# A change to a kernel

A Trainium2 kernel in Tile for eight cores. Each change is traced through the code before it is run; then its result is given, and at the end why.

## The inputs

From the reference program:

~~~python
D_MODEL = 1024
BATCH = 1
SEQ = 256
DEPTH = 2
GRID_W = 64
NA_HEADS = 8
NA_HEAD_DIM = 64
NA_WIDTH = NA_HEADS * NA_HEAD_DIM
NA_KH_MAX = 8
NA_KW = 16
FN_GROUPS = 8
FN_GROUP_DIM = 64
FN_WIDTH = FN_GROUPS * FN_GROUP_DIM
LRU_BLOCKS = 8
LRU_BLOCK_DIM = 64
LRU_WIDTH = LRU_BLOCKS * LRU_BLOCK_DIM
LRU_C = 8.0
CONV_W = 4
CONV_PAD_LEFT = 2
N_BRANCH = 3
BRANCH_WIDTH = 512
SPLITS = [NA_WIDTH, 2 * NA_WIDTH, 3 * NA_WIDTH, 3 * NA_WIDTH + FN_WIDTH,
          3 * NA_WIDTH + FN_WIDTH + LRU_WIDTH, 3 * NA_WIDTH + FN_WIDTH + 2 * LRU_WIDTH]
IN_COLS = 3 * NA_WIDTH + FN_WIDTH + 2 * LRU_WIDTH + N_BRANCH * D_MODEL
D_FF = 3 * D_MODEL
N_EXPERTS = 8
TOP_K = 2
D_FF_EXPERT = D_FF // TOP_K
N_DENSE = (DEPTH + 1) // 2
N_MOE = DEPTH // 2
RMS_EPS = 1e-6
kernel_name = 'hybrid_na_fnet_rglru_moe_encoder'
_drawn_inputs = setup_float32
def setup_float32(seed: int = 0) -> dict:
    key = jax.random.key(0)
    ks = jax.random.split(key, 24)
    f32 = jnp.float32
    def nrm(kk, shape, scale):
        return jax.random.normal(kk, shape, f32) * scale
    a_c = jax.random.uniform(ks[11], (DEPTH, 2, LRU_WIDTH), f32, 0.9, 0.999)
    a_base = a_c ** (1.0 / LRU_C)
    lru_lambda = jnp.log(a_base) - jnp.log1p(-a_base)
    return {
        'x': nrm(ks[0], (BATCH, SEQ, D_MODEL), 1.0),
        'norm_mix_g': 1.0 + nrm(ks[1], (DEPTH, D_MODEL), 0.02),
        'w_in': nrm(ks[2], (DEPTH, D_MODEL, IN_COLS), D_MODEL ** -0.5),
        'b_in': nrm(ks[3], (DEPTH, IN_COLS), 0.02),
        'na_rpb': nrm(ks[4], (DEPTH, NA_HEADS, 2 * NA_KH_MAX - 1, 2 * NA_KW - 1), 0.02),
        'conv_w': nrm(ks[5], (DEPTH, CONV_W, LRU_WIDTH), CONV_W ** -0.5),
        'conv_b': nrm(ks[6], (DEPTH, LRU_WIDTH), 0.02),
        'lru_wa': nrm(ks[7], (DEPTH, 2, LRU_BLOCKS, LRU_BLOCK_DIM, LRU_BLOCK_DIM), LRU_BLOCK_DIM ** -0.5),
        'lru_ba': nrm(ks[8], (DEPTH, 2, LRU_WIDTH), 0.02),
        'lru_wx': nrm(ks[9], (DEPTH, 2, LRU_BLOCKS, LRU_BLOCK_DIM, LRU_BLOCK_DIM), LRU_BLOCK_DIM ** -0.5),
        'lru_bx': nrm(ks[10], (DEPTH, 2, LRU_WIDTH), 0.02),
        'lru_lambda': lru_lambda,
        'w_branch': nrm(ks[12], (DEPTH, N_BRANCH, BRANCH_WIDTH, D_MODEL), BRANCH_WIDTH ** -0.5),
        'w_out': nrm(ks[13], (DEPTH, D_MODEL, D_MODEL), D_MODEL ** -0.5),
        'norm_ffn_g': 1.0 + nrm(ks[14], (DEPTH, D_MODEL), 0.02),
        'ffn_w_gu': nrm(ks[15], (N_DENSE, D_MODEL, 2 * D_FF), D_MODEL ** -0.5),
        'ffn_w_down': nrm(ks[16], (N_DENSE, D_FF, D_MODEL), D_FF ** -0.5),
        'router_w': nrm(ks[17], (N_MOE, D_MODEL, N_EXPERTS), D_MODEL ** -0.5),
        'moe_w_gu': nrm(ks[18], (N_MOE, N_EXPERTS, D_MODEL, 2 * D_FF_EXPERT), D_MODEL ** -0.5),
        'moe_w_down': nrm(ks[19], (N_MOE, N_EXPERTS, D_FF_EXPERT, D_MODEL), D_FF_EXPERT ** -0.5),
        'final_g': 1.0 + nrm(ks[20], (D_MODEL,), 0.02),
    }
def setup_float32(seed=0):
    import zlib
    import numpy as np
    out = dict(_drawn_inputs(seed))
    spreads = {}
    factors = {'na_rpb': 14.599, 'lru_ba': 26.001, 'lru_bx': 7.631, 'final_g': 8.692}
    for name, (base, spread) in spreads.items():
        noise = np.random.default_rng([zlib.crc32(name.encode()), seed]).standard_normal(out[name].shape)
        drawn = base * np.exp(spread * noise) if base else spread * noise
        out[name] = __import__('jax').numpy.asarray(drawn.astype(out[name].dtype))
    for name, factor in factors.items():
        out[name] = (out[name] * factor).astype(out[name].dtype)
    return out
def setup_inputs():
    return {k: jnp.asarray(v).astype(jnp.bfloat16) for k, v in setup_float32(0).items()}
~~~

## The kernel

This version passes the check below. Parts that the changes do not touch are left out, as marked.

~~~python
import contextlib
import numpy as np
import concourse.bass as bass
from concourse import mybir
BF = mybir.dt.bfloat16
F16 = mybir.dt.float16
F32 = mybir.dt.float32
ALU = mybir.AluOpType
AF = mybir.ActivationFunctionType
RG = [list(range(8))]
ALL = ("core_a", "core_b", "hbm")
CAP = 96
def input_shard_spec():
    return {
        "na_rpb": (None, ALL, None, None),
        "conv_w": (None, None, ALL),
        "conv_b": (None, ALL),
        "lru_wa": (None, None, ALL, None, None),
        "lru_wx": (None, None, ALL, None, None),
        "lru_ba": (None, None, ALL),
        "lru_bx": (None, None, ALL),
        "lru_lambda": (None, None, ALL),
# ... lines 23 to 28 left out
def _tables():
# ... lines 30 to 63 left out
    t["oh"] = oh
    return t
def kernel(tc, ins, outs):
    nc = tc.nc
    out = outs[0]
    T = _tables()
    dr = {k: nc.inline_tensor(v, name="tbl_" + k) for k, v in T.items()}
    pid = nc.partition_id()
    with contextlib.ExitStack() as es:
# ... lines 73 to 77 left out
        def W(shape, dt, name, tag=None):
            return wp.tile(shape, dt, name=name, tag=tag or name)
        def S(shape, dt, name, bufs=1, tag=None):
            return ap.tile(shape, dt, name=name, tag=tag or name, bufs=bufs)
        def PS(shape=(128, 512), dt=F32):
            return pp.tile(list(shape), dt, name="bank", tag="bank")
        es.enter_context(tc.manual_schedule(engines={mybir.EngineType.PE, mybir.EngineType.Pool}))
        sy, sc, ve, po, pe = nc.sync, nc.scalar, nc.vector, nc.gpsimd, nc.tensor
        def after(dma, inst):
            tc.add_manual_dep(dma.ins, inst.ins.name,
                              mybir.DependencyInfo(mybir.DependencyClass.Sync, mybir.DependencyReason.DATA))
        ident = W([128, 128], F16, "ident")
        xt = S([128, 2, 1024], BF, "xt", tag="rcv")
        for h in range(2):
            sy.dma_start(out=xt[:, h], in_=ins["x"][0, h * 128:h * 128 + 128, :])
        sc.dma_start(out=ident[:], in_=dr["id"][:, :])
        gn = W([128, 2, 8], BF, "gn")
        sc.dma_start(out=gn[:], in_=ins["norm_mix_g"].rearrange("l (p s) -> p l s", s=8))
        wa = [W([128, 8, 7, 64], BF, f"wa{l}") for l in range(2)]
        wg = [W([128, 8, 3, 128], BF, f"wg{l}") for l in range(2)]
        wb, wo = {}, {}
        SEG = {"q": 0, "k": 1, "v": 2, "uf": 3, "ux": 4, "ug": 5}
        PLACE = [("ux", 0), ("q", 2), ("uf", 3), ("k", 4), ("ug", 5), ("v", 6)]
        win = [ins["w_in"][l].rearrange("(p s) c -> p s c", s=8) for l in range(2)]
        def load_wa(l, nm):
            pl = dict(PLACE)[nm]
            return sy.dma_start(out=wa[l][:, :, pl, :], in_=win[l][:, :, bass.ds(pid * 64 + SEG[nm] * 512, 64)])
        def load_wg(l, k):
            return sy.dma_start(out=wg[l][:, :, k, :], in_=win[l][:, :, bass.ds(pid * 128 + 3072 + k * 1024, 128)])
        def load_wb(l):
            wb[l] = W([128, 3, 4, 128], BF, f"wb{l}", tag="wb")
            return sy.dma_start(out=wb[l][:], in_=ins["w_branch"][l].rearrange("k (p s) c -> p k s c", s=4))
        def load_wo(l):
            wo[l] = W([128, 8, 128], BF, f"wo{l}", tag="wo")
            return sy.dma_start(out=wo[l][:], in_=ins["w_out"][l].rearrange("(p s) c -> p s c", s=8))
        cw = W([128, 2, 4], BF, "cw")
        cb = W([128, 2], BF, "cb")
        for h in range(2):
            po.dma_start(out=cw[h * 64:h * 64 + 64], in_=ins["conv_w"].rearrange("l t d -> d l t"))
        braw = W([128, 2, 2, 64], BF, "braw")
        for j, nm in enumerate(("lru_wa", "lru_wx")):
            po.dma_start(out=braw[:, j], in_=ins[nm].rearrange("l a o c d -> (a o c) l d"))
        lrp = W([128, 3, 2], BF, "lrp")
        for j, nm in enumerate(("lru_lambda", "lru_ba", "lru_bx")):
            po.dma_start(out=lrp[:, j, :], in_=ins[nm].rearrange("l a d -> (a d) l"))
        brow = W([1, 2, 6, 64], BF, "brow")
        load_wa(0, "ux")
        sy.dma_start(out=brow[:, 0], in_=ins["b_in"][0:1, 0:3072].rearrange("o (g r) -> o g r", g=6)[:, :, bass.ds(pid * 64, 64)])
        for nm in ("q", "uf", "k", "ug", "v"):
            load_wa(0, nm)
        c16 = W([128, 576], F16, "c16")
# ... lines 129 to 133 left out
        rb = W([128, 2, 6, 64], BF, "rb")
        rpt = ins["na_rpb"][0, 0, :, :].tensor
        def load_rb(l):
            return [sy.dma_start(out=rb[h * 64:h * 64 + 64, l], in_=bass.AP(rpt, l * 465 + (5 - h) * 31 - 48, [[1, 64], [31, 6], [1, 64]]))
                    for h in range(2)]
        load_rb(0)
# ... lines 140 to 144 left out
        xo = W([128, 2, 128], BF, "xo")
        sy.dma_start(out=xo[:], in_=ins["x"][0].rearrange("(h p) d -> p h d", p=128)[:, :, bass.ds(pid * 128, 128)])
        load_wo(0)
        gor = W([128, 2, 2], BF, "gor")
        for j, nm in enumerate(("norm_ffn_g", "norm_mix_g")):
            sy.dma_start(out=gor[:, j, :], in_=ins[nm].rearrange("l (k q) -> q l k", q=128)[:, :, bass.ds(pid, 1)].rearrange("q l k -> q (l k)"))
        bgr = W([128, 2, 3], BF, "bgr")
        for l in range(2):
            sy.dma_start(out=bgr[:, l, :], in_=ins["b_in"][l, bass.ds(pid * 128 + 3072, 2176)].rearrange("(k q) -> q k", q=128)[:, 0:17:8])
        fgu = W([128, 8, 2, 384], BF, "fgu")
        v = ins["ffn_w_gu"][0].rearrange("(p s) c -> p s c", s=8)
        fdn = W([128, 8, 3, 128], BF, "fdn")
        fdv = ins["ffn_w_down"][0].rearrange("(r p i) c -> p r i c", r=8, i=3)
        late = [lambda hf=hf, j=j: sy.dma_start(out=fgu[:, 4 * hf:4 * hf + 4, j, :], in_=v[:, 4 * hf:4 * hf + 4, bass.ds(pid * 384 + j * 3072, 384)])
                for hf in range(2) for j in range(2)]
        late += [lambda q=q: sy.dma_start(out=fdn[:, 2 * q:2 * q + 2], in_=fdv[:, 2 * q:2 * q + 2]) for q in range(4)]
        mgu = W([128, 8, 3072], BF, "mgu")
        mgv = ins["moe_w_gu"][0, 0].rearrange("(p s) c -> p s c", s=8)
        mdv = ins["moe_w_down"][0, 0].rearrange("(i p) c -> p i c", p=128)
        c32 = W([128, 416], F32, "c32")
        iota, grp = c32[:, 0:288], c32[:, 288:416]
# ... lines 166 to 168 left out
        def mgu_load(m, q, b):
            o = b * 1536 + m * 256
            return lambda: sy.dma_start(out=mgu[:, q * 4:q * 4 + 4, o:o + 256], in_=mgv[:, q * 4:q * 4 + 4, o:o + 256])
        late += [lambda nm=nm: load_wa(1, nm) for nm in ("ux", "q", "uf", "k", "ug", "v")]
        late += [lambda: sy.dma_start(out=brow[:, 1], in_=ins["b_in"][1:2, 0:3072].rearrange("o (g r) -> o g r", g=6)[:, :, bass.ds(pid * 64, 64)])]
        late += [lambda h=h: sy.dma_start(out=rb[h * 64:h * 64 + 64, 1], in_=bass.AP(rpt, 465 + (5 - h) * 31 - 48, [[1, 64], [31, 6], [1, 64]])) for h in range(2)]
        late += [lambda k=k: load_wg(1, k) for k in range(3)]
        late += [lambda: load_wb(1), lambda: load_wo(1)]
        late += [lambda: sy.dma_start(out=c32[:], in_=dr["c32"][:, :]),
                 lambda: sy.dma_start(out=oh[:].rearrange("p a b -> p (a b)"), in_=dr["oh"][bass.ds(pid, 1)].rearrange("o p e -> (o p) e")),
                 lambda: sy.dma_start(out=rw[:], in_=ins["router_w"][0].rearrange("(p s) e -> p s e", s=8))]
        late += [mgu_load(m, q, b) for m in range(6) for q in range(2) for b in range(2)]
        mdn = []
        def mdn_load(i):
            def go():
                if i == 0:
                    t = [W([128, 6, 1024], BF, "mdna", tag="fgu"), W([128, 3, 1024], BF, "mdnb", tag="fdn"), W([128, 3, 1024], BF, "mdnc", tag="wg0")]
                    mdn.extend([t[0][:, i] for i in range(6)] + [t[1][:, i] for i in range(3)] + [t[2][:, i] for i in range(3)])
                return sy.dma_start(out=mdn[i], in_=mdv[:, i, :])
            return go
        late += [mdn_load(i) for i in range(12)]
        late += [lambda g=g: sy.dma_start(out=fg[g * 32:g * 32 + 32, :], in_=ins["final_g"][g * 256:g * 256 + 256].rearrange("(o c) -> o c", o=1).to_broadcast([32, 256])) for g in range(4)]
        def release(n, inst):
            for _ in range(n):
                if late:
                    after(late.pop(0)(), inst)
# ... lines 195 to 204 left out
        gnf = W([128, 8], F32, "gnf")
        ve.tensor_copy(gnf[:], gn[:, 0, :])
        uxp = S([128, 259], F16, "uxp")
        ve.memset(uxp[:], 0.0)
        uxb = W([128, 2, 259], F16, "uxb")
        ve.memset(uxb[:], 0.0)
        bd = W([128, 2, 2, 128], BF, "bd")
        ve.memset(bd[:], 0.0)
        def behind(second, first):
            tc.add_manual_dep(second.ins, first.ins.name,
                              mybir.DependencyInfo(mybir.DependencyClass.NoSync, mybir.DependencyReason.DATA))
        turn = [0]
        def bcast(*jobs):
            turn[0] += 1
            with tc.collective(replica_groups=RG, shared_outs=[j[0] for j in jobs], sems=len(jobs), stream=("even", "odd")[turn[0] % 2]) as cc:
                incs = []
                for i, (dst, src, pattern, sizes, form) in enumerate(jobs):
                    incs.append(cc.remote_dma_broadcast_einops(dst, src, remote_sem=cc.sems[i], sizes=sizes, **{form: pattern}))
                for i, j in enumerate(jobs):
                    cc.wait_inc(cc.sems[i], incs[i], acquire=[j[0]])
        def r_cols(ssum):
            ms = S([128, 2], F32, "ms")
            ims = ve.tensor_scalar(ms[:], ssum, 1.0 / 1024, 1e-6, ALU.mult, ALU.add)
            rc = S([128, 2], F32, "rc")
            po.tensor_tensor(rc[:], ms[:], half[:], ALU.pow)
            return ms, rc, ims
        def r_diag(ms, rc, want_rms):
            dr_ = S([128, 2, 128], F32, "dr")
            for h in range(2):
                ve.tensor_scalar(dr_[:, h, :], ident[:], rc[:, h:h + 1], None, ALU.mult)
            if not want_rms:
                return dr_, None
            rm_ = S([128, 2], F32, "rmsc")
            ve.tensor_tensor(rm_[:], ms[:], rc[:], ALU.mult)
            dm = S([128, 2, 128], F16, "dm")
            for h in range(2):
                ve.tensor_scalar(dm[:, h, :], ident[:], rm_[:, h:h + 1], None, ALU.mult)
            return dr_, dm
        def r_spread(dr_):
            pr = PS()
            pe.matmul(pr[:, 0:256], ones32[:], dr_[:].rearrange("p a b -> p (a b)"), start=True, stop=True)
            r = S([128, 256], F32, "r")
            sc.activation(r[:], pr[:, 0:256], AF.Copy)
            return pr, r
        def residual(pds, hown, gcol, n, mm, meanwhile=None):
            hn = S([128, 256], F32, "hown", bufs=2)
            sso = S([128, 2], F32, "sso")
            xg = S([128, 2, 8, 128], F16, "xg", bufs=2)
            pss = PS()
            jobs = []
            sqs = []
            for t in range(2):
                mm(t)
                tok = slice(t * 128, t * 128 + 128)
                ve.scalar_tensor_tensor(hn[:, tok], pds[t][:, 0:128], 0.5, hown[:, tok], ALU.mult, ALU.add)
                x16 = S([128, 128], F16, f"x16{t}", bufs=2)
                ve.tensor_scalar(x16[:], hn[:, tok], gcol, None, ALU.mult)
                sq = S([128, 128], BF, f"sqo{t}")
                sc.activation(sq[:], hn[:, tok], AF.Square)
                sqs.append(sq)
                jobs.append((xg[:, t], x16[:], "R (d s) f -> S (R d) s f", {"s": 8}, "repeat"))
            fill(x16[:], 2, 128)
            for t in range(2):
                pe.matmul(pss[:, t:t + 1], sqs[t][:], ones[:, 0:1], start=True, stop=True)
            release(n, ve.tensor_copy(sso[:], pss[:, 0:2]))
            ssa = S([128, 8, 2], F32, "ssa")
            jobs.append((ssa[:], sso[:], "R p f -> S p R f", None, "repeat"))
            bcast(*jobs)
            if meanwhile is not None:
                meanwhile()
                fill(x16[:], 6, 128)
            else:
                fill(x16[:], 12, 128)
            ssum = S([128, 2], F32, "ssum")
            ve.tensor_reduce(ssum[:], ssa[:].rearrange("p r h -> p h r"), axis=mybir.AxisListType.X, op=ALU.add)
            return xg, ssum, hn
        scrap = pw.tile([128, 512], F32, name="scrap")
        def fill(src, n, w=256):
            for _ in range(n):
                pe.matmul(scrap[:, 0:w], ident[0:src.shape[0], :], src, start=True, stop=True)
        def mixer(l, xg, rcs, st, gcol, n0, n1, n2, n3, hook):
            w = wa[l]
            ms, rc, _ = rcs
            def half(ps, c0, t, stop=False):
                for s in range(8):
                    lh = w[:, s, c0:c0 + 2, :].rearrange("p a b -> p (a b)")
                    i_ = pe.matmul(ps[:, t * 128:t * 128 + 128], lh, xg[:, t, s, :], start=(t == 0 and s == 0), stop=(stop and t == 1 and s == 7))
                return i_
            def whole(ps, c0, stop=False):
                for s in range(8):
                    lh = w[:, s, c0:c0 + 2, :].rearrange("p a b -> p (a b)")
                    i_ = pe.matmul(ps[:, 0:256], lh, xg[:, :, s, :], start=(s == 0), stop=(stop and s == 7))
                return i_
            def close(ps, c0):
                lh = brep[:, l, c0:c0 + 2, :].rearrange("p a b -> p (a b)")
                for h in range(2):
                    pe.matmul(ps[:, h * 128:h * 128 + 128], lh, dm[:, h, :], start=False, stop=(h == 1))
            def value(h):
                for s in range(8):
                    pe.matmul(pv[:, h, 0:64], xg[:, h, s, :], w[:, s, 6, :], start=(s == 0), stop=(s == 7))
            p3 = PS()
            pc = PS()
            release(n0, whole(p3, 0, True) if l == 0 else half(p3, 0, 0))
            def conv(src, first):
                for t in range(4):
                    pe.matmul(pc[:, 0:256], dg[:, l, t, :], src[:, t:t + 256], start=(first and t == 0), stop=(not first and t == 3))
            if l == 0:
                drd, dm = rr0
                pr, r = r_spread(drd)
                hook(0)
                ve.tensor_tensor(uxp[0:64, 2:258], p3[0:64, 0:256], r[0:64], ALU.mult)
                ve.tensor_tensor(uxp[64:128, 256:0:-1], p3[64:128, 0:256], r[64:128], ALU.mult)
                p1 = PS()
                whole(p1, 2)
                close(p1, 2)
                conv(uxb[:, 0], True)
                p2 = PS()
                whole(p2, 4)
                close(p2, 4)
                conv(uxp, False)
                pv = PS((128, 2, 256))
                value(0)
                value(1)
            else:
                p1 = PS()
                half(p1, 2, 0)
                pv = PS((128, 2, 256))
                value(0)
                half(p3, 0, 1, True)
                p3s = S([128, 256], F32, "p3s")
                sc.activation(p3s[:], p3[:, 0:256], AF.Copy)
                conv(uxb[:, 1], True)
                drd, dm = r_diag(ms, rc, True)
                pr, r = r_spread(drd)
                half(p1, 2, 1)
                close(p1, 2)
# ... lines 341 to 347 left out
            vt = S([128, 2, 64], F16, "vt")
            for h in range(2):
                sc.activation(vt[:, h, :], pv[:, h, 0:64], AF.Copy, scale=rc[:, h:h + 1])
            qf = S([128, 256], F16, "qf")
            ve.tensor_tensor(qf[:], p1[:, 0:256], r[:], ALU.mult)
            c = S([128, 256], F16, "c")
            ve.tensor_scalar(c[:], pc[:, 0:256], cbf[:, l:l + 1], None, ALU.add)
            kg = S([128, 256], F16, "kg")
            ve.tensor_tensor(kg[:], p2[:, 0:256], r[:], ALU.mult)
            prr = PS((128, 2, 256))
            for j in range(2):
                pe.matmul(prr[:, j, :], bd[:, j, l, :], c[:], start=True, stop=True)
            u = kg[64:128, :]
            u2 = S([128, 256], F32, "u2")
            po.tensor_tensor(u2[64:128], u, u, ALU.mult)
            po.tensor_scalar(u2[64:128], u2[64:128], 0.044715, 1.0, ALU.mult, ALU.add)
            tr = S([128, 256], F32, "tr")
            sc.activation(tr[:], prr[:, 0, :], AF.Tanh, scale=0.5, bias=lbh[:, 1, l:l + 1])
            a = S([128, 256], F32, "a")
            sc.activation(a[:], tr[:], AF.Exp, scale=nsp4[:, l:l + 1], bias=nsp4[:, l:l + 1])
            a2 = S([128, 256], F32, "a2")
            po.tensor_tensor(a2[:], a[:], a[:], ALU.mult)
            po.tensor_tensor(u2[64:128], u2[64:128], u, ALU.mult)
            hook(1)
            pS = PS((128, 2, 256))
            for qt in range(2):
                pe.matmul(pS[:, qt, :], qf[0:64, qt * 128:qt * 128 + 128], kg[0:64, :], start=True, stop=True)
            sm = S([128, 2, 256], F32, "sm")
            mx = S([128, 2], F32, "mx")
            for qt in range(2):
                j = 2 - 2 * qt
                ve.tensor_tensor_reduce(sm[:, qt, :], pS[:, qt, :], bias8[:, l, j:j + 4, :].rearrange("p a b -> p (a b)"), 1.0, -3e38, ALU.add, ALU.max, mx[:, qt:qt + 1])
            nm = S([128, 2], F32, "nm")
            pr_ = S([128, 2, 256], F16, "pr_")
            sums = S([128, 2], F32, "sums")
            for qt in range(2):
                inm = ve.tensor_scalar(nm[:, qt:qt + 1], mx[:, qt:qt + 1], -0.125, None, ALU.mult)
                iex = sc.activation(pr_[:, qt, :], sm[:, qt, :], AF.Exp, scale=0.125, bias=nm[:, qt:qt + 1], accum_out=sums[:, qt:qt + 1])
            th = S([128, 256], F32, "th")
            behind(sc.activation(th[:], tr[:], AF.Tanh, scale=sp4[:, l:l + 1], bias=sp4[:, l:l + 1]), iex)
            om = S([128, 256], F32, "om")
            behind(ve.scalar_tensor_tensor(om[:], a2[:], 1.0, th[:], ALU.add, ALU.mult), inm)
            ve.memset(om[:, 0:1], 1.0)
            ti = S([128, 256], F32, "ti")
            behind(sc.activation(ti[:], prr[:, 1, :], AF.Tanh, scale=0.5, bias=lbh[:, 2, l:l + 1]), iex)
            tg = S([128, 256], F32, "tg")
            behind(sc.activation(tg[64:128], u2[64:128], AF.Tanh, scale=0.7978845608028654), iex)
            mul = S([128, 256], F32, "mul")
            sc.activation(mul[:], om[:], AF.Sqrt, scale=0.25)
            pA = PS((128, 2, 256))
            for h in range(2):
                pe.matmul(pA[:, h, 0:128], qf[64:128, h * 128:h * 128 + 128], cds[64:128, :], start=True, stop=True)
            fa = S([128, 2, 128], F16, "fa")
            sc.activation(fa[:], pA[:, :, 0:128], AF.Copy)
            yab = S([64, 2, 256], F16, "yab")
            gs = S([128, 3, 256], F32, "gs")
            def gate(k):
                pg = PS()
                for s in range(8):
                    pe.matmul(pg[:, 0:256], wg[l][:, s, k, :], xg[:, :, s, :], start=(s == 0), stop=(s == 7))
                ve.tensor_tensor(gs[:, k, :], pg[:, 0:256], r[:], ALU.mult)
            gate(0)
            ve.reciprocal(sums[:], sums[:])
            p16 = S([128, 2, 256], F16, "p16")
            for qt in range(2):
                ve.tensor_scalar(p16[:, qt, :], pr_[:, qt, :], sums[:, qt:qt + 1], None, ALU.mult)
            gate(1)
            ic = S([128, 256], F32, "ic")
            ve.scalar_tensor_tensor(ic[:], ti[:], 1.0, c[:], ALU.add, ALU.mult)
            pB = PS()
            n = 0
            for h in range(2):
                for j in range(2):
                    pe.matmul(pB[0:64, 0:256], fa[:, h, j * 64:j * 64 + 64], seq[:, j, h, :], start=(n == 0), stop=(n == 3))
                    n += 1
            sc.activation(yab[:, 1, :], pB[0:64, 0:256], AF.Copy)
            pT = PS((128, 2, 256), F16)
            for qt in range(2):
                for kt in range(2):
                    pe.transpose(pT[:, kt, qt * 128:qt * 128 + 128], p16[:, qt, kt * 128:kt * 128 + 128], ident[:])
            pTs = S([128, 2, 256], F16, "pTs")
            ve.tensor_copy(pTs[:], pT[:])
            py = PS()
            for kt in range(2):
                pe.matmul(py[0:64, 0:256], vt[:, kt, :], pTs[:, kt, :], start=(kt == 0), stop=(kt == 1))
            gl = S([128, 256], F32, "gl")
            ve.scalar_tensor_tensor(gl[64:128], tg[64:128], 1.0, u, ALU.add, ALU.mult)
            ve.tensor_scalar(yab[:, 0, :], py[0:64, 0:256], bv[:, l:l + 1], None, ALU.add)
            bt = S([128, 256], F32, "bt")
            ve.tensor_tensor(bt[:], mul[:], ic[:], ALU.mult)
            hs = S([128, 256], F16, "hs")
            ve.tensor_tensor_scan(hs[:], a[:], bt[:], 0.0, ALU.mult, ALU.add)
            pH = PS()
            pe.matmul(pH[64:128, 0:256], ii[:, 0, :], hs[:], start=True, stop=False)
            pe.matmul(pH[64:128, 0:256], ii[:, 1, :], hs[:, ::-1], start=False, stop=True)
            yc = S([128, 256], F16, "yc")
            release(n1, ve.tensor_tensor(yc[64:128], pH[64:128, 0:256], gl[64:128], ALU.mult))
            gate(2)
            hook(2)
            yAB = S([128, 4, 2, 256], F16, "yAB")
            yC = S([128, 4, 256], F16, "yC")
            bcast((yAB[:], yab[:], "R (d s) b f -> S (R d) s b f", {"s": 4}, "repeat"),
                  (yC[:], yc[64:128], "R (d s) f -> S (R d) s f", {"s": 4}, "repeat"))
            gt = S([128, 3, 256], F16, "gt")
            for k in range(3):
                sc.activation(gt[:, k, :], gs[:, k, :], AF.Tanh, scale=0.5, bias=bgh[:, l, k:k + 1])
            fill(hs[:], 4 * l)
            pk = [PS((128, 4, 128)) for t in range(2)]
            pk2 = PS((128, 4, 128))
            mall = S([128, 2, 8, 128], F16, "mall")
            m = S([128, 2, 3, 128], F16, "m")
            def branch(t, k):
                for s in range(4):
                    rhs = yC[:, s, t * 128:t * 128 + 128] if k == 2 else yAB[:, s, k, t * 128:t * 128 + 128]
                    dst = pk2[:, t, :] if k == 2 else pk[t][:, k, :]
                    pe.matmul(dst, wb[l][:, k, s, :], rhs, start=(s == 0), stop=(s == 3))
            for t in range(2):
                tok = slice(t * 128, t * 128 + 128)
                branch(t, 0)
                branch(t, 1)
                ve.scalar_tensor_tensor(m[:, t, 0:2], gt[:, 0:2, tok], 1.0, pk[t][:, 0:2, :], ALU.add, ALU.mult)
                im = ve.tensor_tensor(m[:, t, 0, :], m[:, t, 0, :], m[:, t, 1, :], ALU.add)
            fill(hs[:], 2)
            jobs = []
            for t in range(2):
                tok = slice(t * 128, t * 128 + 128)
                branch(t, 2)
                behind(ve.scalar_tensor_tensor(m[:, t, 2], gt[:, 2, tok], 1.0, pk2[:, t, :], ALU.add, ALU.mult), im)
                im = ve.tensor_tensor(m[:, t, 0, :], m[:, t, 0, :], m[:, t, 2, :], ALU.add)
                jobs.append((mall[:, t], m[:, t, 0, :], "R (d s) f -> S (R d) s f", {"s": 8}, "repeat"))
            release(n2, im)
            bcast(*jobs)
            fill(m[:, 0, 0, :], 20, 128)
            pds = [PS() for t in range(2)]
            def mm(t):
                for s in range(8):
                    pe.matmul(pds[t][:, 0:128], wo[l][:, s, :], mall[:, t, s, :], start=(s == 0), stop=(s == 7))
            return residual(pds, st["hown"], gcol(), n3, mm)
        ssum = S([128, 2], F32, "ssum")
        sqj = S([128, 1024], BF, "sqj", tag="part")
        for h in range(2):
            isq = sc.activation(sqj[:], xt[:, h, :], AF.Square, accum_out=ssum[:, h:h + 1])
        rcs0 = r_cols(ssum[:])
        xg = S([128, 2, 8, 128], F16, "xg", bufs=2)
        def spin(n):
            for _ in range(n):
                pe.matmul(scrap[:, 0:128], ones[:], ones[:], start=True, stop=True)
        spin(24)
        SB = ((0, 1, 2), (3, 4, 5), (6, 7))
        pxs = [PS((128, 4, 2, 128), BF) for _ in SB]
        for h in range(2):
            for px, ss_ in zip(pxs, SB):
                for k, s in enumerate(ss_):
                    pe.transpose(px[:, k, h, :], xt[:, h, s:1024:8], identb[:])
        spin(12)
        for b, (px, ss_) in enumerate(zip(pxs, SB)):
            for k, s in enumerate(ss_):
                if b == 2:
                    behind(sc.activation(xg[:, :, s, :], px[:, k], AF.Copy, scale=gnf[:, s:s + 1]), isq)
                else:
                    ie = ve.tensor_scalar(xg[:, :, s, :], px[:, k], gnf[:, s:s + 1], None, ALU.mult)
                    if b:
                        behind(ie, rcs0[2])
        rr0 = r_diag(rcs0[0], rcs0[1], True)
        cwf = W([128, 2, 4], F16, "cwf")
        po.tensor_copy(cwf[0:64], cw[0:64])
        po.tensor_copy(cwf[64:128], cw[64:128, :, ::-1])
        dg = W([128, 2, 4, 128], F16, "dg")
        def make_dg(l):
            return ve.tensor_tensor(dg[:, l], ident[:].rearrange("p (o c) -> p o c", o=1).to_broadcast([128, 4, 128]),
                                    cwf[:, l, :].rearrange("p (t o) -> p t o", o=1).to_broadcast([128, 4, 128]), ALU.mult)
        ve.tensor_copy(wa[0][:, :, 1, :], wa[0][:, :, 0, :])
        behind(make_dg(0), rcs0[2])
        for a in range(2):
            po.tensor_copy(bd[a * 64:a * 64 + 64, :, :, a * 64:a * 64 + 64], braw[a * 64:a * 64 + 64])
        cbf = W([128, 2], F32, "cbf")
        lbh = W([128, 3, 2], F32, "lbh")
        po.tensor_scalar(lbh[:], lrp[:], 0.5, None, ALU.mult)
        bgh = W([128, 2, 3], F32, "bgh")
        lf = W([128, 2], F32, "lf")
        neg = W([128, 2], F32, "neg")
        ab = W([128, 2], F32, "ab")
        sp4 = W([128, 2], F32, "sp4")
        nsp4 = W([128, 2], F32, "nsp4")
        sv = W([128, 2], F32, "sv")
        def softplus_head():
            behind(ve.tensor_copy(lf[:], lrp[:, 0, :]), rcs0[2])
            ve.tensor_scalar(neg[:], lf[:], -1.0, None, ALU.mult)
            ve.tensor_tensor(ab[:], lf[:], neg[:], ALU.min)
            ve.tensor_scalar(sp4[:], neg[:], 0.0, 4.0, ALU.max, ALU.mult)
            ew = W([128, 2], F32, "ew")
            sc.activation(ew[:], ab[:], AF.Exp)
            den = W([128, 2], F32, "den")
            po.tensor_scalar(den[:], ew[:], 2.0, None, ALU.add)
            return ew, den
        def softplus_tail(ew, den):
            ve.reciprocal(den[:], den[:])
            po.tensor_tensor(sv[:], ew[:], den[:], ALU.mult)
            s2 = W([128, 2], F32, "s2")
            po.tensor_tensor(s2[:], sv[:], sv[:], ALU.mult)
            poly = W([128, 2], F32, "poly")
            po.tensor_scalar(poly[:], s2[:], 1.0 / 15, 1.0 / 13, ALU.mult, ALU.add)
            for cc in (11, 9, 7, 5, 3, 1):
                po.tensor_tensor(poly[:], poly[:], s2[:], ALU.mult)
                po.tensor_scalar(poly[:], poly[:], 1.0 / cc, None, ALU.add)
            po.tensor_tensor(poly[:], poly[:], sv[:], ALU.mult)
            po.tensor_scalar(poly[:], poly[:], 8.0, None, ALU.mult)
            po.tensor_tensor(sp4[:], sp4[:], poly[:], ALU.add)
            po.tensor_scalar(nsp4[:], sp4[:], -1.0, None, ALU.mult)
        brep = W([128, 2, 7, 64], BF, "brep")
        bias8 = W([128, 2, 6, 64], F32, "bias8")
        bv = W([64, 2], F32, "bv")
        def prep_bias(l):
            pbx = PS()
            for h in range(2):
                pe.matmul(pbx[h * 64:h * 64 + 64, 0:1], brow[0:1, l, SEG["ux"], :], ones[0:1, 0:1], start=True, stop=True)
            pe.matmul(pbx[0:64, 1:2], brow[0:1, l, SEG["v"], :], ones[0:1, 0:1], start=True, stop=True)
            pb = PS()
            for nm, pl in PLACE + [("ux", 1)]:
                pe.matmul(pb[:, pl * 64:pl * 64 + 64], ones[0:1, :], brow[0:1, l, SEG[nm], :], start=True, stop=True)
            sc.activation(brep[:, l].rearrange("p a b -> p (a b)"), pb[:, 0:448], AF.Copy)
            bux = S([128, 1], F32, "bux")
            ve.tensor_copy(bux[:], pbx[:, 0:1])
            ve.tensor_copy(bv[:, l:l + 1], pbx[0:64, 1:2])
            for lo, hi, o in ((0, 64, 2), (64, 128, 1)):
                ve.tensor_scalar(uxb[lo:hi, l, o:o + 256], row1[lo:hi], bux[lo:hi], None, ALU.mult)
        def prep_rpb(l):
            prb = PS((128, 8, 64))
            pe.matmul(prb[:, 0:6, :].rearrange("p a b -> p (a b)"), flip, rb[:, l].rearrange("p a b -> p (a b)"), start=True, stop=True)
            ve.scalar_tensor_tensor(bias8[:, l], prb[:, 0:6, :], 8.0, msk[:].rearrange("p (o c) -> p o c", o=1).to_broadcast([128, 6, 64]), ALU.mult, ALU.add)
        st = {}
        gow = W([128, 2, 2], F32, "gow")
        def hook0(i):
            if i == 0:
                prep_bias(0)
                ed = softplus_head()
                for h in range(2):
                    po.dma_start(out=cb[h * 64:h * 64 + 64], in_=ins["conv_b"].rearrange("l d -> d l"))
                softplus_tail(*ed)
                po.tensor_copy(cbf[:], cb[:])
            elif i == 1:
                prep_rpb(0)
            else:
                hown = S([128, 256], F32, "hown", bufs=2)
                px = PS((128, 4, 256), BF)
                for h in range(2):
                    pe.transpose(px[:, 0, h * 128:h * 128 + 128], xo[:, h, :], identb[:])
                ve.tensor_copy(hown[:], px[:, 0, :])
                po.tensor_copy(gow[:], gor[:])
                po.tensor_scalar(bgh[:], bgr[:], 0.5, None, ALU.mult)
                st["hown"] = hown
        xg, ssum, hown = mixer(0, xg, rcs0, st, lambda: gow[:, 0, 0:1], 5, 3, 2, 7, hook0)
        ms, rc, _ = r_cols(ssum[:])
        acts = []
        jobs = []
        for i in range(3):
            pgu = PS((128, 2, 256))
# ... lines 605 to 616 left out
            ve.tensor_tensor(gu[:], pgu[:], r[:].rearrange("p (o c) -> p o c", o=1).to_broadcast([128, 2, 256]), ALU.mult)
            tg = S([128, 256], F16, "tgf", bufs=2)
            sc.activation(tg[:], gu[:, 0, :], AF.Tanh, scale=0.5)
            gg = S([128, 256], F16, "gg", bufs=2)
            ve.scalar_tensor_tensor(gg[:], tg[:], 1.0, gu[:, 0, :], ALU.add, ALU.mult)
            act = S([128, 256], F16, f"act{i}")
            im = ve.tensor_tensor(act[:], gg[:], gu[:, 1, :], ALU.mult)
            aall = S([128, 8, 256], F16, f"aall{i}", tag=("part", "rcv", "mall")[i])
            acts.append(aall)
            jobs.append((aall[:], act[:], "R p f -> S p R f", None, "repeat"))
        release(2, im)
        bcast(*jobs)
        pds = [PS() for t in range(2)]
        for i in range(2):
# ... lines 631 to 633 left out
        def mm(t):
            for s in range(8):
                pe.matmul(pds[t][:, 0:128], fdn[:, s, 2, :], acts[2][:, s, t * 128:t * 128 + 128], start=False, stop=(s == 7))
        def next_layer():
            behind(make_dg(1), im)
            behind(ve.tensor_copy(wa[1][:, :, 1, :], wa[1][:, :, 0, :]), im)
            prep_bias(1)
            prep_rpb(1)
# ... lines 642 to 651 left out
        ve.tensor_copy(lg[:], pl[:, :, 0:8])
        xtok = S([128, 2, 8, 128], F16, "xtok", tag="yAB")
        for h in range(2):
            pt = PS((128, 8, 128), F16)
            for s in range(8):
                pe.transpose(pt[:, s, :], xg[:, h, s, :], ident[:])
            sc.activation(xtok[:, h], pt[:], AF.Copy)
        fill(xg[:, 0, 0:2, :].rearrange("p a b -> p (a b)"), 10)
        m8 = S([128, 2, 8], F32, "m8")
        for h in range(2):
# ... lines 662 to 664 left out
        own = S([128, 2], F32, "own")
        ve.tensor_reduce(own[:], lo[:], axis=mybir.AxisListType.X, op=ALU.add)
        mk = S([128, 2], F16, "mk")
        ve.tensor_tensor(mk[:], own[:], m8[:, :, 1], ALU.is_ge)
# ... lines 669 to 673 left out
        pe.matmul(ppos[:, 2:3], ones[:], mk[:, 1:2], start=False, stop=True)
        fill(xg[:, 0, 0:2, :].rearrange("p a b -> p (a b)"), 10)
        pos = S([128, 2], F32, "pos")
        ve.tensor_copy(pos[:], ppos[:, 0:2])
# ... lines 678 to 682 left out
        def combine():
            ve.tensor_scalar(d[:], own[:], 2.0, None, ALU.mult)
            ve.tensor_tensor(d[:], d[:], m8[:, :, 0], ALU.subtract)
            ve.tensor_tensor(d[:], d[:], m8[:, :, 1], ALU.subtract)
            ve.tensor_tensor(d[:], d[:], rc[:], ALU.mult)
            sc.activation(d[:], d[:], AF.Tanh, scale=0.5)
            ve.tensor_scalar(d[:], d[:], 0.25, 0.25, ALU.mult, ALU.add)
            ve.tensor_tensor(d[:], d[:], mk[:], ALU.mult)
# ... lines 691 to 706 left out
        def scatter_matrix(c0, tag="pct"):
            pcw = S([128, 2, CAP], F16, "pcw")
            ppc = PS((128, 1024), F16)
            for h in range(2):
                ve.tensor_scalar(pcw[:, h, :], iota[:, c0:c0 + CAP], pos[:, h:h + 1], d[:, h:h + 1], ALU.is_equal, ALU.mult)
                pe.transpose(ppc[0:CAP, h * 128:h * 128 + 128], pcw[:, h, :], ident[:])
            pct = S([128, 256], F16, "pct", tag=tag)
            ve.tensor_copy(pct[0:CAP], ppc[0:CAP, 0:256])
            return pct
# ... lines 716 to 758 left out
        def put_copy(e, h, pq):
            if h:
                sc.activation(parts_all[:, e, h, :], pq[:], AF.Copy)
            else:
                ve.tensor_copy(parts_all[:, e, h, :], pq[:])
        pz = PS()
        ET = mybir.EngineType
        n_own = nc.values_load(cnt[0:1, 0:1], engines=[ET.PE, ET.Activation, ET.DVE, ET.Pool, ET.SP], min_val=0, max_val=256)
        def put_add(e, h, pq):
            ve.tensor_tensor(parts_all[:, e, h, :], pq[:], parts_all[:, e, h, :], ALU.add)
# ... lines 769 to 800 left out
~~~

## The check

Each version is built for the chip and then run in the instruction-level simulator with its race detector on. The run must end, and the outputs must be finite and agree with the reference within bounds. A version can fail by a data race, a semaphore race, a deadlock, NaN or inf, wrong values, a read of memory that it has not written, or a refusal by the build. The simulator fills memory that was never written with NaN and refuses most reads of bytes that still belong to an earlier tile. Tile gives a tile its slot at its first write; tiles of one tag take their slots in the order in which the code first writes them, while other ready work may be reordered; a deadlock over slots is found when the kernel is built.

## Change 1, to the kernel above

~~~diff
--- before.py
+++ after.py
@@ -113,6 +113,8 @@
         cw = W([128, 2, 4], BF, "cw")
         cb = W([128, 2], BF, "cb")
         for h in range(2):
+            sc.dma_start(out=cb[h * 64:h * 64 + 64], in_=ins["conv_b"].rearrange("l d -> d l"))
+        for h in range(2):
             po.dma_start(out=cw[h * 64:h * 64 + 64], in_=ins["conv_w"].rearrange("l t d -> d l t"))
         braw = W([128, 2, 2, 64], BF, "braw")
         for j, nm in enumerate(("lru_wa", "lru_wx")):
@@ -214,14 +216,18 @@
             tc.add_manual_dep(second.ins, first.ins.name,
                               mybir.DependencyInfo(mybir.DependencyClass.NoSync, mybir.DependencyReason.DATA))
         turn = [0]
-        def bcast(*jobs):
+        def entry(*dsts):
             turn[0] += 1
-            with tc.collective(replica_groups=RG, shared_outs=[j[0] for j in jobs], sems=len(jobs), stream=("even", "odd")[turn[0] % 2]) as cc:
-                incs = []
-                for i, (dst, src, pattern, sizes, form) in enumerate(jobs):
-                    incs.append(cc.remote_dma_broadcast_einops(dst, src, remote_sem=cc.sems[i], sizes=sizes, **{form: pattern}))
-                for i, j in enumerate(jobs):
-                    cc.wait_inc(cc.sems[i], incs[i], acquire=[j[0]])
+            cm = tc.collective(replica_groups=RG, shared_outs=list(dsts), sems=len(dsts), stream=("even", "odd")[turn[0] % 2])
+            return cm, cm.__enter__()
+        def bcast(*jobs, entered=None):
+            cm, cc = entered or entry(*[j[0] for j in jobs])
+            incs = []
+            for i, (dst, src, pattern, sizes, form) in enumerate(jobs):
+                incs.append(cc.remote_dma_broadcast_einops(dst, src, remote_sem=cc.sems[i], sizes=sizes, **{form: pattern}))
+            for i, j in enumerate(jobs):
+                cc.wait_inc(cc.sems[i], incs[i], acquire=[j[0]])
+            cm.__exit__(None, None, None)
         def r_cols(ssum):
             ms = S([128, 2], F32, "ms")
             ims = ve.tensor_scalar(ms[:], ssum, 1.0 / 1024, 1e-6, ALU.mult, ALU.add)
@@ -325,6 +331,7 @@
                 pv = PS((128, 2, 256))
                 value(0)
                 value(1)
+                hook(1)
             else:
                 p1 = PS()
                 half(p1, 2, 0)
@@ -357,6 +364,9 @@
             prr = PS((128, 2, 256))
             for j in range(2):
                 pe.matmul(prr[:, j, :], bd[:, j, l, :], c[:], start=True, stop=True)
+            yAB = S([128, 4, 2, 256], F16, "yAB")
+            yC = S([128, 4, 256], F16, "yC")
+            ent = entry(yAB[:], yC[:])
             u = kg[64:128, :]
             u2 = S([128, 256], F32, "u2")
             po.tensor_tensor(u2[64:128], u, u, ALU.mult)
@@ -368,7 +378,6 @@
             a2 = S([128, 256], F32, "a2")
             po.tensor_tensor(a2[:], a[:], a[:], ALU.mult)
             po.tensor_tensor(u2[64:128], u2[64:128], u, ALU.mult)
-            hook(1)
             pS = PS((128, 2, 256))
             for qt in range(2):
                 pe.matmul(pS[:, qt, :], qf[0:64, qt * 128:qt * 128 + 128], kg[0:64, :], start=True, stop=True)
@@ -391,9 +400,9 @@
             ti = S([128, 256], F32, "ti")
             behind(sc.activation(ti[:], prr[:, 1, :], AF.Tanh, scale=0.5, bias=lbh[:, 2, l:l + 1]), iex)
             tg = S([128, 256], F32, "tg")
-            behind(sc.activation(tg[64:128], u2[64:128], AF.Tanh, scale=0.7978845608028654), iex)
             mul = S([128, 256], F32, "mul")
-            sc.activation(mul[:], om[:], AF.Sqrt, scale=0.25)
+            imul = sc.activation(mul[:], om[:], AF.Sqrt, scale=0.25)
+            behind(sc.activation(tg[64:128], u2[64:128], AF.Tanh, scale=0.7978845608028654), imul)
             pA = PS((128, 2, 256))
             for h in range(2):
                 pe.matmul(pA[:, h, 0:128], qf[64:128, h * 128:h * 128 + 128], cds[64:128, :], start=True, stop=True)
@@ -405,11 +414,11 @@
                 pg = PS()
                 for s in range(8):
                     pe.matmul(pg[:, 0:256], wg[l][:, s, k, :], xg[:, :, s, :], start=(s == 0), stop=(s == 7))
-                ve.tensor_tensor(gs[:, k, :], pg[:, 0:256], r[:], ALU.mult)
-            gate(0)
-            ve.reciprocal(sums[:], sums[:])
+                return ve.tensor_tensor(gs[:, k, :], pg[:, 0:256], r[:], ALU.mult)
+            behind(gate(0), inm)
             p16 = S([128, 2, 256], F16, "p16")
             for qt in range(2):
+                ve.reciprocal(sums[:, qt:qt + 1], sums[:, qt:qt + 1])
                 ve.tensor_scalar(p16[:, qt, :], pr_[:, qt, :], sums[:, qt:qt + 1], None, ALU.mult)
             gate(1)
             ic = S([128, 256], F32, "ic")
@@ -420,7 +429,7 @@
                 for j in range(2):
                     pe.matmul(pB[0:64, 0:256], fa[:, h, j * 64:j * 64 + 64], seq[:, j, h, :], start=(n == 0), stop=(n == 3))
                     n += 1
-            sc.activation(yab[:, 1, :], pB[0:64, 0:256], AF.Copy)
+            behind(sc.activation(yab[:, 1, :], pB[0:64, 0:256], AF.Copy), imul)
             pT = PS((128, 2, 256), F16)
             for qt in range(2):
                 for kt in range(2):
@@ -436,22 +445,20 @@
             bt = S([128, 256], F32, "bt")
             ve.tensor_tensor(bt[:], mul[:], ic[:], ALU.mult)
             hs = S([128, 256], F16, "hs")
-            ve.tensor_tensor_scan(hs[:], a[:], bt[:], 0.0, ALU.mult, ALU.add)
+            ihs = ve.tensor_tensor_scan(hs[:], a[:], bt[:], 0.0, ALU.mult, ALU.add)
+            behind(gate(2), ihs)
             pH = PS()
             pe.matmul(pH[64:128, 0:256], ii[:, 0, :], hs[:], start=True, stop=False)
             pe.matmul(pH[64:128, 0:256], ii[:, 1, :], hs[:, ::-1], start=False, stop=True)
             yc = S([128, 256], F16, "yc")
             release(n1, ve.tensor_tensor(yc[64:128], pH[64:128, 0:256], gl[64:128], ALU.mult))
-            gate(2)
             hook(2)
-            yAB = S([128, 4, 2, 256], F16, "yAB")
-            yC = S([128, 4, 256], F16, "yC")
             bcast((yAB[:], yab[:], "R (d s) b f -> S (R d) s b f", {"s": 4}, "repeat"),
-                  (yC[:], yc[64:128], "R (d s) f -> S (R d) s f", {"s": 4}, "repeat"))
+                  (yC[:], yc[64:128], "R (d s) f -> S (R d) s f", {"s": 4}, "repeat"), entered=ent)
             gt = S([128, 3, 256], F16, "gt")
             for k in range(3):
                 sc.activation(gt[:, k, :], gs[:, k, :], AF.Tanh, scale=0.5, bias=bgh[:, l, k:k + 1])
-            fill(hs[:], 4 * l)
+            fill(hs[:], 2 + 2 * l)
             pk = [PS((128, 4, 128)) for t in range(2)]
             pk2 = PS((128, 4, 128))
             mall = S([128, 2, 8, 128], F16, "mall")
@@ -467,7 +474,6 @@
                 branch(t, 1)
                 ve.scalar_tensor_tensor(m[:, t, 0:2], gt[:, 0:2, tok], 1.0, pk[t][:, 0:2, :], ALU.add, ALU.mult)
                 im = ve.tensor_tensor(m[:, t, 0, :], m[:, t, 0, :], m[:, t, 1, :], ALU.add)
-            fill(hs[:], 2)
             jobs = []
             for t in range(2):
                 tok = slice(t * 128, t * 128 + 128)
@@ -546,11 +552,10 @@
             s2 = W([128, 2], F32, "s2")
             po.tensor_tensor(s2[:], sv[:], sv[:], ALU.mult)
             poly = W([128, 2], F32, "poly")
-            po.tensor_scalar(poly[:], s2[:], 1.0 / 15, 1.0 / 13, ALU.mult, ALU.add)
-            for cc in (11, 9, 7, 5, 3, 1):
-                po.tensor_tensor(poly[:], poly[:], s2[:], ALU.mult)
-                po.tensor_scalar(poly[:], poly[:], 1.0 / cc, None, ALU.add)
-            po.tensor_tensor(poly[:], poly[:], sv[:], ALU.mult)
+            po.tensor_scalar(poly[:], s2[:], 1.0 / 15, None, ALU.mult)
+            for cc in (13, 11, 9, 7, 5, 3):
+                po.scalar_tensor_tensor(poly[:], poly[:], 1.0 / cc, s2[:], ALU.add, ALU.mult)
+            po.scalar_tensor_tensor(poly[:], poly[:], 1.0, sv[:], ALU.add, ALU.mult)
             po.tensor_scalar(poly[:], poly[:], 8.0, None, ALU.mult)
             po.tensor_tensor(sp4[:], sp4[:], poly[:], ALU.add)
             po.tensor_scalar(nsp4[:], sp4[:], -1.0, None, ALU.mult)
@@ -581,10 +586,8 @@
             if i == 0:
                 prep_bias(0)
                 ed = softplus_head()
-                for h in range(2):
-                    po.dma_start(out=cb[h * 64:h * 64 + 64], in_=ins["conv_b"].rearrange("l d -> d l"))
                 softplus_tail(*ed)
-                po.tensor_copy(cbf[:], cb[:])
+                behind(ve.tensor_copy(cbf[:], cb[:]), rcs0[2])
             elif i == 1:
                 prep_rpb(0)
             else:
~~~

### Trace

1. Hunks in order.
   - `cb` is loaded by two `sc.dma_start` at the top.
   - `bcast` is split into `entry` (enters the collective) and a body that sends, waits and exits.
   - `hook(1)` moves to just after `value(1)`, inside `l == 0` only.
   - `yAB`/`yC` and `ent = entry(...)` move to just after the `prr` matmuls.
   - `tg` moves behind the Sqrt that writes `mul`.
   - The DVE half of `gate(0)` goes behind `inm`, and `reciprocal(sums)` is split by column.
   - The `yab[:, 1]` copy goes behind `imul`.
   - `gate(2)` moves before `pH`, with its DVE half behind `ihs`.
   - `fill(hs)` counts change.
   - `poly` is rewritten with `po.scalar_tensor_tensor`.
   - The `cb` DMA leaves `hook0`, and `cbf` is copied on DVE behind `rcs0[2]`.

2. `cb`: who writes its bytes before the copy? h=0 writes partitions 0..63 and h=1 writes 64..127, each from a [64, 2] view of the sharded `conv_b`. All 128 x 2 elements are covered. The dtype is BF on both sides, so no cast is asked of the ACT queue; the Trainium skill's DMA page reserves casts and accumulation for the software path. The reader `ve.tensor_copy(cbf[:], cb[:])` touches the same tile, so a data dependency is drawn. `cbf` exists before `mixer(0)` and is read by `c` through `cbf[:, l:l + 1]` after `hook(0)` has run. Closed.

3. `entry` and `bcast`: in the other calls `entered` is None, so `entered or entry(...)` enters with the same destinations as before. `jobs` has two items for the mixer and `entry(yAB[:], yC[:])` asks for `sems=2`, which matches `cc.sems[0]` and `cc.sems[1]`. `ent` is a non-empty tuple, hence true.

4. Does the stream parity change? The visible collectives in order are: mixer 0 yab, turn 1 odd; mixer 0 mall, turn 2 even; residual, turn 3 odd; acts, turn 4 even. Between `entry` and its `bcast` lie `gate` calls, `release` and `hook(2)`. For layer 0 `hook(2)` holds transposes and copies and no `bcast`. Numbering is kept and no collective nests in another. The layer 1 hook is in left-out lines.

5. Can an early ready announcement let a peer overwrite bytes still in use? In layer 0 `yAB` and `yC` have no earlier user. In layer 1 the same tags were last read by the layer 0 `branch` matmuls. Naming the new tiles in `shared_outs` makes their slots wait for release of the old ones. `xtok` with `tag="yAB"` is written after layer 1's mixer. No printed line between `entry` and `bcast` touches either tile, so the window holds no local reader.

6. Could that wait be circular, or could two ready counts of one stream mix? The layer 0 matmuls precede layer 1 on PE and need nothing from the new entry. A core enters turn n+1 after issuing turn n's send on Pool in the written order. For layer 1's moved entry that payload derives from the turn n-1 data of all peers, and a peer sends turn n-1 only after consuming its ready counts. The count of the same parity is therefore already used. For layer 0's first entry there is no predecessor. Every core runs the same sequence, so none waits for a core that skips the entry.

7. `hook(1)`: in layer 0 it runs `prep_rpb(0)`, reading `flip`, `rb[:, 0]` (both halves loaded by `load_rb(0)`) and `msk`. It writes `bias8[:, 0]`, defined before `mixer(0)`, and the reader `tensor_tensor_reduce` is later. In layer 1 the call disappears. `next_layer` calls `prep_rpb(1)` itself, so `bias8[:, 1]` has a printed writer.

8. Banks at that point: first writes run p3, pr, pbx, pb, p1, pc, p2, pv, prb. With `scrap` holding one of the eight, at most seven serve `bank`. Seven are used up to p2, so pv and prb need two back. p3 is freed by the two `uxp` multiplies, pr by the `r` copy and pbx by `bux`/`bv`. All of these run on ACT or DVE from data PE has already issued. Then prr is the sixth live bank beside p1, pc, p2, pv, prb, and pS is at most the seventh. The drains of those (`qf`, `c`, `kg`, `vt`, `bias8`) need no later PE work. No slot cycle appears.

9. NoSync edges. `gate(0)` behind `inm`: `inm` needs `mx` from pS, issued on PE before gate 0. Chain for `imul`: `om`, which needs `th` and follows `inm`; `th` follows `iex`, which needs `nm`. `tg` behind `imul` feeds only `gl`, which nothing in that chain reads. The `yab` copy holds pB until `imul`, again with no PE dependency ahead of it. Each pair sits on one engine, and real data dependencies retain their semaphores.

10. `gate(2)` before pH: PE issues eight matmuls into a new bank, then pH. The DVE multiply follows `ihs`, which needs `a`, `mul` and `ic`, none of which comes from gate 2 or pH. While it waits, pg2 holds one bank and pH takes another; pT and py were drained by `pTs` and `yab[:, 0]`. `gs[:, 2]` is still written before the `gt` activations. `wg[l]` slice 2 is read earlier, but its load was issued before the mixer or is ordered by the tile dependency. Does it still hold at `release(n1)`? `release(n1)` sits after `gate(2)` in the text, and a reuse of `wg0` would wait for that reader in any case.

11. `reciprocal(sums[:, qt])` for qt = 0, 1: each column is written by its own `accum_out`, inverted once, then read by `p16[:, qt]`. The values are as before.

12. `poly` by hand: start s2/15. Trip cc=13 gives (s2/15 + 1/13)s2; trip cc=7 adds 1/7 to the running sum and multiplies by s2; the last trip cc=3 gives (... + 1/3)s2. Then (poly + 1)·sv. The old code gave (...·s2 + 1)·sv, the same polynomial of seven terms plus the leading 1/15. Six trips against six before, with 13 moved into the list and 1 moved out: consistent. Operands are F32 in SBUF, so the PSUM ban on GpSimd does not bite. Whether the build accepts this opcode on Pool, the Trainium skill does not say; its partition-start refusal concerns differing starts, and all of these start at 0.

13. `fill(hs[:], 2 + 2 * l)` reads a written [128, 256] F16 tile and writes 256 F32 columns of `scrap`, one bank, with start and stop set. Dropping the other fill removes no wait that data needs.

14. Weighing: no certain fault was found. The riskiest new access is the peers' write into `yAB`/`yC` after an early ready; `shared_outs=list(dsts)` together with the tags' release closes it. The remaining doubt is the Pool opcode and the builder's handling of a collective held open. The forecast is a pass.

Verdict before the run: it passes the check (chance of passing: 82 in 100).

### Result

The version was refused by the build.

~~~text
ValueError: I-350: Engine Pool is invalid for TensorScalarPtr instruction. Must be DVE. A scalar_tensor_tensor runs only on the Vector engine (DVE), and the compiler refuses the program. Use nc.vector.scalar_tensor_tensor
~~~

## Trying a fix

The build refuses `scalar_tensor_tensor` on Pool: the message's TensorScalarPtr is that operation, and I-350 is the name of the refused instruction. The change set it off in `softplus_tail`, where `po.scalar_tensor_tensor` stands in the loop over `(13, 11, 9, 7, 5, 3)` and in the `sv` line. That makes seven refused instructions, six from the loop and one after it. Step 12 left this opcode open as a doubt, and the verdict passed over it. To keep the fused form, the repair must supply an engine that accepts it. Moving both lines to `ve` keeps the shorter evaluation, while the old Pool pairs would undo it. Operands `poly`, `s2` and `sv` are F32 SBUF tiles from partition 0. No other printed `po.scalar_tensor_tensor` exists.

~~~diff
--- before.py
+++ after.py
@@ -555,6 +555,6 @@
             po.tensor_scalar(poly[:], s2[:], 1.0 / 15, None, ALU.mult)
             for cc in (13, 11, 9, 7, 5, 3):
-                po.scalar_tensor_tensor(poly[:], poly[:], 1.0 / cc, s2[:], ALU.add, ALU.mult)
-            po.scalar_tensor_tensor(poly[:], poly[:], 1.0, sv[:], ALU.add, ALU.mult)
+                ve.scalar_tensor_tensor(poly[:], poly[:], 1.0 / cc, s2[:], ALU.add, ALU.mult)
+            ve.scalar_tensor_tensor(poly[:], poly[:], 1.0, sv[:], ALU.add, ALU.mult)
             po.tensor_scalar(poly[:], poly[:], 8.0, None, ALU.mult)
             po.tensor_tensor(sp4[:], sp4[:], poly[:], ALU.add)
~~~

All seven fused operations now run on DVE with unchanged arithmetic. Tile draws the waits from Pool's first write of `poly` to DVE and from DVE's last write back to Pool's multiply by 8. No tile or bank is added, and the DVE steps need no PE result, so no new slot cycle arises. The refusal may have hidden a second fault, chiefly the collective held open over Pool work or the layer 1 hook in left-out lines. A pass remains likely. Chance of passing: 80 in 100.

The patched version passed the check.

The pass confirms that the builder accepts the seven fused calls on DVE and that the refusal hid no second fault that the check reports; the patched version was not run on a chip. The patch cures the fault for the check. It gives up keeping this chain on Pool, since `poly` now passes from Pool to DVE and back. Restoring the Pool pairs would be another place to mend, at the price of the fused form.

## Why change 1 failed

The deciding rule comes from the builder: `scalar_tensor_tensor` joins a tensor, a scalar and a second tensor in one instruction, and only the Vector engine takes it. No operand, shape or order of events matters. The earlier kernel kept to the rule by pairing `po.tensor_tensor` with `po.tensor_scalar` for each term, and both calls are accepted on Pool.

On a chip. The build refuses this version, so no program exists and nothing reaches a chip.

The trace in hindsight. Step 12 went wrong. It checked the polynomial and the memory of the operands but left open whether the build accepts the opcode on Pool, and step 14 kept "the Pool opcode" as a doubt under a forecast of a pass. The printed code gave a warning: every printed `scalar_tensor_tensor` of the passing kernel is `ve.`, while the printed `po.` calls are only `tensor_tensor`, `tensor_scalar`, `tensor_copy` and DMAs. The old loop also spent two Pool instructions per term where one fused call would do. That pattern suggests the limit without proving it; the message proves it.

The same step's count is right: "seven terms plus the leading 1/15" makes eight coefficients in all, 1/15 down to 1/3 and 1. Its claim that the polynomials agree holds.

Step 8 overcounts when it calls prr the sixth live bank beside p1, pc, p2, pv and prb. The matmuls into prr read `c`, the DVE result that drains pc, so pc is no longer live then. Likewise the matmuls into pS read `qf` and `kg`, so p1 and p2 are drained before pS is written. The error is on the safe side, and the step's conclusion stands. The pass of the patched version bears out that no slot deadlock exists. It also settles step 14's other doubt, the collective held open, as far as the check goes.

To carry over. When a change puts an instruction kind on an engine that did not issue it before, check that the engine accepts that kind; for `scalar_tensor_tensor` the builder accepts only the Vector engine, even with all operands in SBUF.
